# A change to a kernel

A Trainium2 kernel in raw Bass. Each change is traced through the code before it is run; then its result is given, and at the end why.

## The inputs

From the reference program:

~~~python
D_MODEL = 1024
BATCH = 1
SEQ = 256
DEPTH = 2
A_HEAD_DIM = 64
A_HEADS = D_MODEL // A_HEAD_DIM
DILATED_PAIRS = ((128, 1), (512, 4), (2048, 16))
DBLK = 128
MLA_HEADS = D_MODEL // 64
Q_RANK = 3 * D_MODEL // 8
KV_RANK = D_MODEL // 4
NOPE_DIM = 64
ROPE_DIM = 32
QK_DIM = NOPE_DIM + ROPE_DIM
V_DIM = 64
QBLK = 128
ROPE_THETA = 10000.0
N_EXPERTS = 64
N_GROUPS = 8
TOPK_GROUPS = 4
TOP_K = 6
EXPERT_DIM = D_MODEL // 4
SHARED_DIM = D_MODEL // 4
ROUTED_SCALE = 2.5
EXPERT_BLOCK = 256
NORM_EPS = 1e-6
kernel_name = 'yoco_dilated_mla_moe_adaln_block'
_drawn_inputs = setup_inputs
def setup_inputs(seed: int = 0) -> dict:
    key = jax.random.key(seed)
    ks = jax.random.split(key, 40)
    ctr = [0]
    def nxt():
        ctr[0] += 1
        return ks[ctr[0] - 1]
    f32 = jnp.float32
    D = D_MODEL
    n_a, n_b = _layer_split()
    def w(shape, fan_in, scale=1.0):
        return jax.random.normal(nxt(), shape, f32) * (scale * fan_in ** -0.5)
    def gain(shape):
        return 1.0 + 0.05 * jax.random.normal(nxt(), shape, f32)
    def small(shape, s):
        return s * jax.random.normal(nxt(), shape, f32)
    x = jax.random.normal(nxt(), (BATCH, SEQ, D), f32)
    c = jax.random.normal(nxt(), (BATCH, D), f32)
    pos = (jnp.arange(SEQ, dtype=jnp.int32)[None, :]
           + jax.random.randint(nxt(), (BATCH, 1), 0, 64, dtype=jnp.int32))
    return {
        'x': x, 'c': c, 'pos': pos,
        'ada_w': w((DEPTH, D, 6 * D), D, 0.5),
        'ada_b': small((DEPTH, 6 * D), 0.05),
        'norm1_g': gain((DEPTH, D)),
        'norm2_g': gain((DEPTH, D)),
        'a_w_qkv': w((n_a, D, 3 * A_HEADS * A_HEAD_DIM), D),
        'a_q_norm': gain((n_a, A_HEAD_DIM)),
        'a_k_norm': gain((n_a, A_HEAD_DIM)),
        'a_w_o': w((n_a, A_HEADS * A_HEAD_DIM, D), A_HEADS * A_HEAD_DIM),
        'kv_ada_w': w((D, 2 * D), D, 0.5),
        'kv_ada_b': small((2 * D,), 0.05),
        'kv_norm_g': gain((D,)),
        'kv_w_down': w((D, KV_RANK + ROPE_DIM), D),
        'kv_latent_norm': gain((KV_RANK,)),
        'kv_w_uk': w((KV_RANK, MLA_HEADS * NOPE_DIM), KV_RANK),
        'kv_w_uv': w((KV_RANK, MLA_HEADS * V_DIM), KV_RANK),
        'kv_k_norm': gain((QK_DIM,)),
        'b_w_dq': w((n_b, D, Q_RANK), D),
        'b_q_latent_norm': gain((n_b, Q_RANK)),
        'b_w_uq': w((n_b, Q_RANK, MLA_HEADS * QK_DIM), Q_RANK),
        'b_q_norm': gain((n_b, QK_DIM)),
        'b_w_o': w((n_b, MLA_HEADS * V_DIM, D), MLA_HEADS * V_DIM),
        'moe_w_router': w((DEPTH, D, N_EXPERTS), D),
        'moe_router_bias': small((DEPTH, N_EXPERTS), 0.01),
        'moe_w_gate_up': w((DEPTH, N_EXPERTS, D, 2 * EXPERT_DIM), D),
        'moe_w_down': w((DEPTH, N_EXPERTS, EXPERT_DIM, D), EXPERT_DIM),
        'moe_shared_gate_up': w((DEPTH, D, 2 * SHARED_DIM), D),
        'moe_shared_down': w((DEPTH, SHARED_DIM, D), SHARED_DIM),
    }
def setup_inputs(seed=0):
    import zlib
    import numpy as np
    out = dict(_drawn_inputs(seed))
    spreads = {}
    factors = {'kv_norm_g': 4.284,
     'kv_latent_norm': 3.358,
     'kv_k_norm': 5.584,
     'b_q_latent_norm': 4.97,
     'b_q_norm': 7.57}
    for name, (base, spread) in spreads.items():
        noise = np.random.default_rng([zlib.crc32(name.encode()), seed]).standard_normal(out[name].shape)
        drawn = base * np.exp(spread * noise) if base else spread * noise
        out[name] = __import__('jax').numpy.asarray(drawn.astype(out[name].dtype))
    for name, factor in factors.items():
        out[name] = (out[name] * factor).astype(out[name].dtype)
    return out
~~~

## The kernel

This version passes the check below. Parts that the changes do not touch are left out, as marked.

~~~python
from contextlib import ExitStack
import numpy as np
import concourse.bass as bass
from concourse import mybir
P = 128
F32 = mybir.dt.float32
F32R = mybir.dt.float32r
I32 = mybir.dt.int32
ALU = mybir.AluOpType
ACT = mybir.ActivationFunctionType
AX_X = mybir.AxisListType.X
N = 256
NT = N // P
D = 1024
KT = D // P
H = 16
HD = 64
QR = 384
KVR = 256
ROPE = 32
QK = HD + ROPE
QW = 4 * QK
E = 64
G = 8
TOPG = 4
TOPK = 6
FE = 256
ROUTED_SCALE = 2.5
THETA = 10000.0
EPS = 1e-6
C = 64
FIRST_ADA = 8
OVER = 24
ITEMS = E + OVER
ADA_COL = 256
MASKED = -1e30
PI = float(np.float32(3.1415925))
RING = 5
CH = 2048
SC = 3 * P
# ... lines 41 to 45 left out
NCONST = _at
# ... lines 47 to 52 left out
NROWS = _at
NROWS_B = NROWS - P
def constants():
    c = np.zeros((P, NCONST), np.float32)
    q = np.arange(P)[:, None]
    k = np.arange(P)[None, :]
    def put(name, value):
        c[:, CO[name][0]:CO[name][1]] = value
# ... lines 61 to 65 left out
    put("logcount", np.where((dist >= 0) & (seen > 0), np.log(np.maximum(seen, 1)), MASKED))
    put("causal", np.where(dist >= 0, 0.0, MASKED))
    put("slot1", np.arange(1, C + 1)[None, :])
    put("iota", np.arange(OVER)[None, :])
    put("inv", np.power(np.float32(THETA), -np.arange(ROPE // 2, dtype=np.float32) / (ROPE // 2))[None, :])
    put("row", q)
    put("eps", EPS)
    put("halfpi", np.pi / 2)
    return c
def build(nc: bass.Bass, t: dict, out: bass.AP):
    with ExitStack() as ctx:
        sems = {}
        def sem(name):
            if name not in sems:
                sems[name] = ctx.enter_context(nc.semaphore(name))
            return sems[name]
        def sb(name, shape, dt=F32, scope=ctx):
            return scope.enter_context(nc.sbuf_tensor(name, shape, dt))
        bank = [ctx.enter_context(nc.psum_tensor(f"bank{i}", [P, 512], F32)) for i in range(8)]
        x = sb("x", [P, NT, D])
        xn = sb("xn", [P, NT, D])
        hT = sb("hT", [P, KT, N])
        gate = sb("gate", [P, 2, D])
        ring = sb("ring", [P, RING, CH])
        w_gu = [sb(f"w_gu{u}", [P, KT, 2 * FE]) for u in range(2)]
        w_dn = [sb(f"w_dn{u}", [P, FE // P, D]) for u in range(2)]
        w_router = sb("w_router", [P, 2, KT, E])
        cst = sb("cst", [P, NCONST])
        vcol = sb("vcol", [P, NROWS])
        bias_row = sb("bias_row", [P, 2, E])
        ropeg = sb("ropeg", [P, 2, ROPE])
        pos_q = sb("pos_q", [P, NT], I32)
        pos_qf = sb("pos_qf", [P, NT])
        csilu = sb("csilu", [P, KT])
        ada_row = sb("ada_row", [P, 256])
        mod = sb("mod", [P, 2 * 48 + 16])
        amp = sb("amp", [P, 5, KT])
        qk_gain = sb("qk_gain", [P, 2])
        small = sb("small", [P, 64])
        eps_c = cst[:, CO["eps"][0]:CO["eps"][1]]
        def const(name, rows=P):
            return cst[0:rows, CO[name][0]:CO[name][1]]
        def col(name, i=0, n=1, rows=P):
            return vcol[0:rows, VR[name][0] + i:VR[name][0] + i + n]
        with ExitStack() as early:
            rows_a = sb("rows_a", [P, P], scope=early)
            rows_b = sb("rows_b", [P, P], scope=early)
            diag = sb("diag", [P, KT, P], scope=early)
            pos_k = sb("pos_k", [P, N], I32, scope=early)
            pos_kf = sb("pos_kf", [P, N], scope=early)
        with ExitStack() as att:
            qT = sb("qT", [P, H, N], scope=att)
            kT = sb("kT", [P, H, N], scope=att)
# ... lines 119 to 123 left out
            rsum = sb("rsum", [P, H, NT], scope=att)
            with ExitStack() as first:
                qkn = sb("qkn", [P, 3, NT * N], scope=first)
                sq = sb("sq", [P, 2, NT * N], scope=first)
                ssq = sb("ssq", [P, 8, 8], scope=first)
                srt = sb("srt", [P, 8, 8], scope=first)
                srs = sb("srs", [P, 8, 8], scope=first)
            with ExitStack() as heads:
                s_sb = sb("s_sb", [P, 4, SC], scope=heads)
                p_sb = sb("p_sb", [P, 4, SC], scope=heads)
                pT_sb = sb("pT_sb", [P, 4, SC], scope=heads)
            with ExitStack() as second:
                q_sb = sb("q_sb", [P, NT, H, QK], scope=second)
                k_sb = sb("k_sb", [P, NT, H, QK], scope=second)
                kpe = sb("kpe", [P, NT, ROPE], scope=second)
                flat_kT = kT[:, :, :].rearrange("p h n -> p (h n)")
                at = [0]
                def in_kT(*shape):
                    n = int(np.prod(shape))
                    v = flat_kT[:, at[0]:at[0] + n]
                    at[0] += n
                    names = "abcd"[:len(shape)]
                    return v.rearrange(f"p ({' '.join(names)}) -> p {' '.join(names)}", **dict(zip(names, shape)))
                lat_kv = in_kT(NT, KVR)
                lat_q = in_kT(NT, QR)
# ... lines 149 to 153 left out
            def hs_row(r):
                return hs_rs[:, r, :, :].rearrange("p t h -> p (t h)")
            hkvT = qT[:, 0:8, :]
        with ExitStack() as moe:
            h_tok = sb("h_tok", [P, NT, D], scope=moe)
            y_hi = sb("y_hi", [P, D], F32R, scope=moe)
# ... lines 160 to 163 left out
            selw = sb("selw", [P, NT, 2, C], scope=moe)
            xg = sb("xg", [P, KT, 2 * C], scope=moe)
            sg = sb("sg", [P, FE], scope=moe)
            hh = sb("hh", [P, FE], scope=moe)
            hhT = sb("hhT", [P, FE // P, 2 * C], scope=moe)
            sh_g = sb("sh_g", [P, FE // P, N], scope=moe)
            sh_h = sb("sh_h", [P, FE // P, N], scope=moe)
            slot_of = sb("slot_of", [P, NT, ITEMS + 2], scope=moe)
            w_of = sb("w_of", [P, NT, ITEMS + 2], scope=moe)
            score = sb("score", [P, NT, E], scope=moe)
            choice = sb("choice", [P, NT, E + 2], scope=moe)
            left = sb("left", [P, NT, E + 2], scope=moe)
            chosen = sb("chosen", [P, NT, E], scope=moe)
            gsort = sb("gsort", [P, NT, G, 8], scope=moe)
            gsc = sb("gsc", [P, NT, G + TOPG], scope=moe)
            gleft = sb("gleft", [P, NT, G + TOPG], scope=moe)
            gtop = sb("gtop", [P, NT, 8], scope=moe)
            gmask = sb("gmask", [P, NT, G], scope=moe)
            etop = sb("etop", [P, NT, 8], scope=moe)
            rden = sb("rden", [P, NT], scope=moe)
            rtT = sb("rtT", [E, 2, N], scope=moe)
            count = sb("count", [E, 4], scope=moe)
            flag = sb("flag", [E, 4], scope=moe)
            place = sb("place", [E, 4], scope=moe)
            onehot = sb("onehot", [E, 5, OVER], scope=moe)
            tab_f = sb("tab_f", [1, OVER + 1], scope=moe)
            tab_i = sb("tab_i", [1, OVER + 2], I32, scope=moe)
        junk = sb("junk", [P, D])
        def q_flat(ti):
            return q_sb[:, ti, :, :].rearrange("p h d -> p (h d)")
        def rows_loads():
            loads = []
            for name in ("ada_b", "norm1_g", "norm2_g", "kv_ada_b", "kv_norm_g", "c", "b_q_latent_norm", "kv_latent_norm"):
                r0, r1 = VR[name]
                src = t[name]
                if len(src.shape) == 2:
                    src = src.rearrange("l (k p) -> (l k) p", p=P)
                else:
                    src = src.rearrange("(k p) -> k p", p=P)
                tile, off = (rows_a, 0) if r0 < P else (rows_b, P)
                loads.append((tile[r0 - off:r1 - off, :], src))
            for name, n, reps in (("a_q_norm", HD, 2), ("a_k_norm", HD, 2), ("b_q_norm", QK, 1), ("kv_k_norm", QK, 1)):
                src = t[name] if len(t[name].shape) == 2 else t[name].rearrange("(a n) -> a n", a=1)
                r = VR[name][0] - P
                for rep in range(reps):
                    loads.append((rows_b[r:r + 1, rep * n:rep * n + n], src))
            return loads
        ROWS_IN = 16 * len(rows_loads())
        chunks = []
        def chunk(name, src, k, n):
            chunks.append((name, src, k, n))
        def by_rows(w):
            return w.rearrange("(k p) n -> p k n", p=P)
        def ada_chunk(n):
            src, j = (t["ada_w"][n // 24], n % 24) if n < 48 else (t["kv_ada_w"], n - 48)
            chunk(("ada", n), by_rows(src)[:, :, j * 256:(j + 1) * 256], KT, 256)
# ... lines 220 to 231 left out
        for l in range(2):
# ... lines 233 to 244 left out
            for j in range(4):
                chunk(("wo", l, j), wo[:, :, j * 256:(j + 1) * 256], KT, 256)
            sgu = by_rows(t["moe_shared_gate_up"][l])
            for j in range(2):
                chunk(("sgu", l, j), sgu[:, :, j * 256:(j + 1) * 256], KT, 256)
            chunk(("sdn", l, 0), by_rows(t["moe_shared_down"][l]), 2, D)
        number = {c[0]: i for i, c in enumerate(chunks)}
        def slot(name):
            i = number[name]
            _, _, k, n = chunks[i]
            return ring[:, i % RING, 0:k * n].rearrange("p (k n) -> p k n", k=k)
        def link(eng, ins):
            s = sem("chain_" + eng[0])
            eng[1] += 1
            ins.then_inc(s, 1)
            eng[2].wait_ge(s, eng[1])
        block = ctx.enter_context(nc.Block())
        @block.sync
        def _(sp):
            def load_chunks(names):
                for name in names:
                    i = number[name]
                    _, src, k, n = chunks[i]
                    if i >= RING:
                        sp.wait_ge(sem("chunk_used"), i - RING + 1)
                    sp.dma_start(slot(name), src).then_inc(sem(f"chunk_in{i % RING}"), 16)
            def expert_pair(l, i, e0, e1, first):
                for half in range(2):
                    if not first:
                        sp.wait_ge(sem(f"gu_done{l}"), 2 * i + half - 1)
                    for u, e in ((0, e0), (1, e1)):
                        ks = slice(half * KT // 2, (half + 1) * KT // 2)
                        sp.dma_start(w_gu[u][:, ks, :], gu_src[l](e)[:, ks, :]).then_inc(sem(f"gu_in{l}{half}"), 16)
                for u, e in ((0, e0), (1, e1)):
                    if not first:
                        sp.wait_ge(sem(f"down_done{l}"), 2 * i + u - 1)
                    sp.dma_start(w_dn[u][:, :, :], dn_src[l](e)).then_inc(sem(f"dn_in{l}{u}"), 16)
            gu_all = t["moe_w_gate_up"].rearrange("l e (k p) n -> l p e k n", p=P)
            dn_all = t["moe_w_down"].rearrange("l e (k p) n -> l p e k n", p=P)
            gu_src = [lambda e, l=l: gu_all[l][:, bass.ds(e, 1), :, :].rearrange("p e k n -> p (e k) n") for l in range(2)]
            dn_src = [lambda e, l=l: dn_all[l][:, bass.ds(e, 1), :, :].rearrange("p e k n -> p (e k) n") for l in range(2)]
            order = [c[0] for c in chunks]
            cut = [number[("sdn", 0, 0)] + 1, len(order)]
            done = 0
            for l in range(2):
                before_wo = number[("wo", l, 0)]
                if l == 0:
                    load_chunks(order[0:before_wo])
                    done = before_wo
                else:
                    sp.wait_ge(sem("x_new"), 2)
                expert_pair(l, 0, 0, 1, True)
                load_chunks(order[done:cut[l]])
                done = cut[l]
                if l == 0:
                    ahead = order[done:done + RING]
                with sp.Fori(1, E // 2) as i:
                    expert_pair(l, i, 2 * i, 2 * i + 1, False)
                sp.wait_ge(sem("table"), l + 1)
                trips = sp.value_load(tab_i[0:1, OVER:OVER + 1], min_val=E // 2, max_val=ITEMS // 2)
                with sp.If(trips > E // 2):
                    with sp.Fori(E // 2, trips) as i:
                        e0 = sp.value_load(tab_i[0:1, bass.ds(2 * i - E, 1)], min_val=0, max_val=E - 1)
                        e1 = sp.value_load(tab_i[0:1, bass.ds(2 * i - E + 1, 1)], min_val=0, max_val=E - 1)
                        expert_pair(l, i, e0, e1, False)
                if l == 0:
                    load_chunks(ahead)
                    done += RING
            sp.wait_ge(sem("x_new"), 4)
            sp.dma_start(out.rearrange("b (t p) d -> p (b t) d", p=P), x[:, :, :]).then_inc(sem("stored"), 16)
            sp.wait_ge(sem("stored"), 16)
        @block.tensor
        def _(pe):
            def use(name):
                i = number[name]
                pe.wait_ge(sem(f"chunk_in{i % RING}"), 16 * (i // RING + 1))
                return slot(name)
            def used(ins):
                ins.then_inc(sem("chunk_used"), 1)
            def mm(o, a, b, first, last):
                return nc.tensor.matmul(o, a, b, start=first, stop=last)
            def tr(o, a, rows=P):
                return nc.tensor.transpose(o, a, const("ident")[0:rows, 0:rows])
            def norm_transposes(n):
                pe.wait_ge(sem("xn_ready"), 2 * n + 2)
                for j in range(4):
                    for kk in range(2):
                        for ti in range(NT):
                            k = 2 * j + kk
                            last = tr(bank[j][:, kk * N + ti * P:kk * N + (ti + 1) * P], xn[:, ti, k * P:(k + 1) * P])
                    last.then_inc(sem("xT_ps"), 1)
                pe.wait_ge(sem("hT_dve"), 2 * (n + 1))
                pe.wait_ge(sem("hT_act"), 2 * (n + 1))
            ada_next = [0]
            def ada_columns():
                n = ada_next[0]
                pe.wait_ge(sem("row_sb"), n)
                for m in range(2):
                    c = ADA_COL + 2 * (n - 1) + m
                    last = mm(bank[7][:, c:c + 1], ada_row[:, m * P:(m + 1) * P], const("ones")[:, 0:1], True, True)
                return last
            def ada_step():
                if ada_next[0]:
                    ada_columns()
                w = use(("ada", ada_next[0]))
                for k in range(KT):
                    r = 32 * (k % 4)
                    last = mm(bank[7][r:r + 1, 0:256], csilu[:, k:k + 1], w[:, k, :], k < 4, k >= 4)
                used(last)
                ada_next[0] += 1
            def gates(l):
                for g in range(2):
                    pe.wait_ge(sem("diag"), 2 * l + g + 1)
                    for half in range(2):
                        b = bank[half]
                        mm(b[:, :], const("ones"), diag[:, 4 * half:4 * half + 4, :].rearrange("p k n -> p (k n)"), True, True)\
                            .then_inc(sem("gate_ps"), 1)
                    pe.wait_ge(sem("gate_sb"), 2 * (2 * l + g) + 2)
            def attention(l, q_of, k_of):
                heads, pairs = H * l, H // 2 * l
                def scores(g):
                    if g >= 2:
                        pe.wait_ge(sem("s_ready"), heads + 2 * g - 2)
                    for c0, c1, kn in ((0, P, P), (P, SC, N)):
                        for h in (2 * g, 2 * g + 1):
                            last = mm(bank[h % 4][:, c0:c1], q_of(h)[:, c0:c0 + P], k_of(h)[:, 0:kn], True, True)
                    last.then_inc(sem("s_ps"), 1)
                def p_transposes(h):
                    pe.wait_ge(sem("p_norm"), heads + h + 1)
                    if h >= 2:
                        pe.wait_ge(sem("pT_sb"), heads + h - 1)
                    for c in range(3):
                        last = tr(bank[4 + h % 2][:, c * P:(c + 1) * P], p_sb[:, h % 4, c * P:(c + 1) * P])
                    last.then_inc(sem("pT_ps"), 1)
                def values(g):
                    pe.wait_ge(sem("pT_sb"), heads + 2 * g + 2)
                    if g >= 1:
                        pe.wait_ge(sem("o_sb"), pairs + g)
                    for q, c, ti in ((0, 0, 0), (1, 1, 0), (1, 2, 1)):
                        for u, h in enumerate((2 * g, 2 * g + 1)):
                            last = mm(bank[6][u * HD:(u + 1) * HD, q * P:(q + 1) * P], v_sb[:, ti, h * HD:(h + 1) * HD],
                                      pT_sb[:, h % 4, c * P:(c + 1) * P], c < 2, c != 1)
                    last.then_inc(sem("o_ps"), 1)
# ... lines 388 to 402 left out
                for c in range(4):
                    w = use(("wo", l, c))
                    for ti in range(NT):
                        for k in range(KT):
                            last = mm(bank[4 + c][:, ti * N:(ti + 1) * N], hT[:, k, ti * P:(ti + 1) * P], w[:, k, :],
                                      k == 0, k == KT - 1)
                    used(last)
            def experts(l):
                for ti in range(NT):
                    for k in range(KT):
                        last = mm(bank[4][:, ti * E:(ti + 1) * E], hT[:, k, ti * P:(ti + 1) * P], w_router[:, l, k, :],
                                  k == 0, k == KT - 1)
                last.then_inc(sem("logits"), 1)
                for j in range(4):
                    ti, half = j // 2, j % 2
                    for k in range(4):
                        last = tr(bank[j][:, k * P:(k + 1) * P], hT[:, 4 * half + k, ti * P:(ti + 1) * P])
                    last.then_inc(sem("h_ps"), 1)
                def shared_gate_up(j):
                    w = use(("sgu", l, j))
                    for f in range(2):
                        for k in range(KT):
                            last = mm(bank[6 + j][:, f * N:(f + 1) * N], w[:, k, f * P:(f + 1) * P], hT[:, k, :],
                                      k == 0, k == KT - 1)
                    used(last)
                shared_gate_up(0)
                pe.wait_ge(sem("chosen"), l + 1)
                pe.wait_ge(sem("score"), l + 1)
                mm(bank[4][:, 0:E], const("tri"), chosen[:, 0, :], True, True)
                mm(bank[4][:, E:2 * E], const("ones"), chosen[:, 0, :], True, False)
                mm(bank[4][:, E:2 * E], const("tri"), chosen[:, 1, :], False, True).then_inc(sem("ranks"), 1)
                for ti in range(NT):
                    last = mm(bank[5][0:E, 0:1], chosen[:, ti, :], const("ones")[:, 0:1], ti == 0, ti == NT - 1)
                last.then_inc(sem("counts"), 1)
                shared_gate_up(1)
                pe.wait_ge(sem("flags"), l + 1)
                mm(bank[5][0:E, 4:7], const("tri")[0:E, 0:E], flag[:, 0:3], True, False)
                mm(bank[5][0:E, 5:7], const("ones")[0:E, 0:E], flag[:, 0:2], False, False)
                mm(bank[5][0:E, 6:7], const("ones")[0:E, 0:E], flag[:, 0:1], False, True)
                mm(bank[5][0:1, 8:9], flag[:, 3:4], const("ones")[0:E, 0:1], True, True).then_inc(sem("places"), 1)
                pe.wait_ge(sem("slots"), l + 1)
                pe.wait_ge(sem("sh_g"), l + 1)
# ... lines 445 to 449 left out
                pe.wait_ge(sem("sh_h"), l + 1)
                pe.wait_ge(sem("tabT"), l + 1)
                pe.wait_ge(sem("onehot"), l + 1)
                for ti in range(NT):
                    o = bank[7][:, ti * OVER:(ti + 1) * OVER]
                    for c in range(3):
                        mm(o, rtT[:, 0, ti * P:(ti + 1) * P], onehot[:, c, :], c == 0, False)
                    mm(o, const("ones")[0:E, :], onehot[:, 3, :], False, True)
                for ti in range(NT):
                    mm(bank[7][:, 64 + ti * OVER:64 + (ti + 1) * OVER], rtT[:, 1, ti * P:(ti + 1) * P], onehot[:, 4, :],
                       True, True)
                mm(bank[7][0:1, 128:128 + OVER], const("row")[0:E, :], onehot[:, 4, :], True, True)\
                    .then_inc(sem("over_ps"), 1)
                w = use(("sdn", l, 0))
                pe.wait_ge(sem("h_act"), 2 * l + 2)
                pe.wait_ge(sem("h_dve"), 2 * l + 2)
                for ti in range(NT):
                    for half in range(2):
                        for f in range(2):
                            last = nc.tensor.matmul(bank[2 * ti + half][:, :], sh_h[:, f, ti * P:(ti + 1) * P],
                                                    w[:, f, half * 512:(half + 1) * 512], start=f == 0, stop=False,
                                                    skip_group_check=True)
                used(last)
                pe.wait_ge(sem("table"), l + 1)
                def gate_up(p):
                    pe.wait_ge(sem(f"xg_ready{l}"), p + 1)
                    pe.wait_ge(sem(f"st_ready{l}"), p + 1)
                    for half in range(2):
                        pe.wait_ge(sem(f"gu_in{l}{half}"), 32 * p + 32)
                        for k in range(half * KT // 2, (half + 1) * KT // 2):
                            for u in range(2):
                                last = mm(bank[5][u * C:(u + 1) * C, :], xg[:, k, u * C:(u + 1) * C], w_gu[u][:, k, :],
                                          k == 0, k == KT - 1)
                        last.then_inc(sem(f"gu_done{l}"), 1)
                def scatter(count, stop):
                    pe.wait_ge(sem(f"y_act{l}"), 2 * count)
                    pe.wait_ge(sem(f"y_dve{l}"), count)
                    for ti in range(NT):
                        for half in range(2):
                            for y in (y_hi, y_lo):
                                last = nc.tensor.matmul(bank[2 * ti + half][:, :], st[:, ti * P:(ti + 1) * P],
                                                        y[:, half * 512:(half + 1) * 512], start=False,
                                                        stop=stop and y is y_lo, skip_group_check=True)
                    return last
                def gather(count):
                    pe.wait_ge(sem(f"sel_ready{l}"), count)
                    for k in range(KT):
                        b = bank[4 if k < 4 else 7]
                        for ti in range(NT):
                            last = mm(b[:, (k % 4) * P:(k % 4 + 1) * P], h_tok[:, ti, k * P:(k + 1) * P],
                                      sel[:, ti, :, :].rearrange("p u c -> p (u c)"), ti == 0, ti == NT - 1)
                    last.then_inc(sem(f"gath_done{l}"), 1)
                def middle(p):
                    pe.wait_ge(sem(f"hh_ready{l}"), p + 1)
                    for f in range(2):
                        last = tr(bank[6][:, f * P:(f + 1) * P], hh[:, f * P:(f + 1) * P])
                    last.then_inc(sem(f"hhT_done{l}"), 1)
                def weights_transposed(p):
                    pe.wait_ge(sem(f"selw_ready{l}"), p + 1)
                    for ti in range(NT):
                        last = tr(bank[5][:, ti * P:(ti + 1) * P], selw[:, ti, :, :].rearrange("p u c -> p (u c)"))
                    last.then_inc(sem(f"stT_done{l}"), 1)
                def down(p):
                    pe.wait_ge(sem(f"hhT_sb{l}"), p + 1)
                    for u in range(2):
                        pe.wait_ge(sem(f"dn_in{l}{u}"), 16 * p + 16)
                    for half in range(2):
                        if half == 1:
                            pe.wait_ge(sem(f"xg_ready{l}"), p + 2)
                        for f in range(2):
                            for u in range(2):
                                ins = mm(bank[6 + half][u * C:(u + 1) * C, :], hhT[:, f, u * C:(u + 1) * C],
                                         w_dn[u][:, f, half * 512:(half + 1) * 512], f == 0, f == 1)
                                if half == 1 and f == 1:
                                    ins.then_inc(sem(f"down_done{l}"), 1)
                gather(1)
                trips = pe.value_load(tab_i[0:1, OVER:OVER + 1], min_val=E // 2, max_val=ITEMS // 2)
                with pe.Fori(0, trips) as p:
                    gate_up(p)
                    scatter(p + 1, False)
                    middle(p)
                    gather(p + 2)
                    weights_transposed(p)
                    down(p)
                scatter(trips + 1, True).then_inc(sem("routed"), 1)
            pe.wait_ge(sem("rows_in"), ROWS_IN)
            pe.wait_ge(sem("const_in"), 16)
            tr(bank[7][:, 0:P], rows_a[:, :])
            nc.tensor.transpose(bank[7][:, P:NROWS], rows_b[0:NROWS_B, :], const("ident")[0:NROWS_B, 0:NROWS_B])\
                .then_inc(sem("vcol_ps"), 1)
            pe.wait_ge(sem("csilu"), 1)
            for n in range(FIRST_ADA):
                ada_step()
            ada_columns().then_inc(sem("ada_ps"), 1)
            norm_transposes(0)
            def qk_transposes(c):
                pe.wait_ge(sem("qkv_sb"), c + 1)
                if c >= 2:
                    pe.wait_ge(sem("qkT_sb"), c - 1)
                for b2 in range(2):
                    for ti in range(NT):
                        last = tr(bank[4 + c % 2][:, b2 * N + ti * P:b2 * N + (ti + 1) * P],
                                  qkn[:, c % 3, ti * N + b2 * P:ti * N + (b2 + 1) * P])
                last.then_inc(sem("qkT_ps"), 1)
            for c in range(12):
                w = use(("qkv", 0, c))
                if c >= 4:
                    pe.wait_ge(sem("qkv_sb"), c - 3)
                for ti in range(NT):
                    for k in range(KT):
                        last = mm(bank[c % 4][:, ti * N:(ti + 1) * N], hT[:, k, ti * P:(ti + 1) * P], w[:, k, :],
                                  k == 0, k == KT - 1)
                used(last)
# ... lines 563 to 567 left out
            pe.wait_ge(sem("qkT_sb"), 8)
            pair = lambda tt: (lambda h: tt[HD * (h % 2):HD * (h % 2) + HD, h // 2, :])
            attention(0, pair(qT), pair(kT))
            norm_transposes(1)
            experts(0)
            norm_transposes(2)
            for i, (name, b, n) in enumerate(((("kvd", 1, 0), 4, KVR), (("kvd", 1, 1), 5, ROPE), (("dq", 1, 0), 6, 256),
                                              (("dq", 1, 1), 7, QR - 256))):
                w = use(name)
                src = hkvT if name[0] == "kvd" else hT
                for ti in range(NT):
                    for k in range(KT):
                        last = mm(bank[b][:, ti * n:(ti + 1) * n], src[:, k, ti * P:(ti + 1) * P], w[:, k, :],
                                  k == 0, k == KT - 1)
                used(last)
# ... lines 583 to 587 left out
            def up(name, src, kn, n, banks):
                w = use(name)
                for ti in range(NT):
                    for half, b in enumerate(banks[ti]):
                        for k in range(kn):
                            last = mm(bank[b][:, 0:n], src[:, k, ti * P:(ti + 1) * P], w[:, k, half * n:(half + 1) * n],
                                      k == 0, k == kn - 1)
                used(last)
# ... lines 596 to 616 left out
            for g in range(8):
                pe.wait_ge(sem("qk_norm"), g // 2 + 2)
                for side, (src, b) in enumerate(((q_sb, 0), (k_sb, 2))):
                    if g >= 2:
                        pe.wait_ge(sem("mT_act" if side == 0 else "mT_dve"), g - 1)
# ... lines 622 to 634 left out
        def _(act):
            A = ["act", 0, act]
            def after(name):
                act.wait_ge(sem("chunk_used"), number[name] + 1)
            def copy(o, i, **kw):
                return nc.scalar.activation(o, i, ACT.Copy, **kw)
            act.dma_start(x[:, :, :], t["x"].rearrange("b (t p) d -> p (b t) d", p=P)).then_inc(sem("x_in"), 16)
            act.dma_start(cst[:, :], t["consts"]).then_inc(sem("const_in"), 16)
# ... lines 643 to 652 left out
            act.dma_start(pos_k[:, :], t["pos"].broadcast_to([P, N])).then_inc(sem("small_in"), 16)
            act.dma_start(pos_q[:, :], t["pos"].rearrange("b (t p) -> p (b t)", p=P), allow_slow_non_contiguous=True).then_inc(sem("small_in"), 16)
            act.wait_ge(sem("vcol"), 1)
            nc.scalar.activation(csilu[:, :], col("c", 0, 8), ACT.Silu).then_inc(sem("csilu"), 1)
            def ada_rows(n):
                after(("ada", n))
                copy(ada_row[:, :], bank[7][:, 0:256]).then_inc(sem("row_sb"), 1)
            def gates(l):
                for g in range(2):
                    if l == 1 and g == 0:
                        act.wait_ge(sem("x_new"), 2)
                    for half in range(2):
                        act.wait_ge(sem("gate_ps"), 2 * (2 * l + g) + half + 1)
                        copy(gate[:, g, half * 512:(half + 1) * 512], bank[half][:, :]).then_inc(sem("gate_sb"), 1)
            def norm(n, outs):
                if n == 0:
                    act.wait_ge(sem("x_in"), 16)
                else:
                    act.wait_ge(sem("x_new"), n)
                for ti in range(NT):
                    link(A, nc.scalar.activation(junk[:, :], x[:, ti, :], ACT.Square, accum_out=small[:, ti:ti + 1]))
# ... lines 674 to 684 left out
            def attention(l):
                heads, pairs = H * l, H // 2 * l
                for g in range(H // 2 + 3):
# ... lines 688 to 705 left out
                    if g >= 3:
                        act.wait_ge(sem("o_ps"), pairs + g - 2)
                        copy(hT[:, g - 3, :], bank[6][:, 0:N]).then_inc(sem("o_sb"), 1)
                gates(l)
            def experts(l):
# ... lines 711 to 719 left out
                def gathered(count):
                    act.wait_ge(sem(f"gath_done{l}"), count)
                    for b, k in ((7, 4), (4, 0)):
                        last = copy(xg[:, k:k + 4, :].rearrange("p k c -> p (k c)"), bank[b][:, :])
                    last.then_inc(sem(f"xg_ready{l}"), 1)
# ... lines 725 to 727 left out
                with act.Fori(0, trips) as p:
                    act.wait_ge(sem(f"gu_done{l}"), 2 * p + 2)
                    nc.scalar.activation(sg[:, :], bank[5][:, 0:FE], ACT.Silu).then_inc(sem(f"silu_done{l}"), 1)
                    gathered(p + 2)
                    act.wait_ge(sem(f"st_ready{l}"), p + 2)
                    act.wait_ge(sem(f"down_done{l}"), 2 * p + 2)
                    for half in range(2):
                        copy(y_hi[:, half * 512:(half + 1) * 512], bank[6 + half][:, :], scale=w_slot[:, :])\
# ... lines 736 to 797 left out
            def qk_root(n):
                act.wait_ge(sem("qk_ss"), n + 1)
                r = slice(0, 32) if n == 0 else slice(8 * n - 8, 8 * n)
                nc.scalar.activation(hs_row(3 if n == 0 else 2)[:, r], hs_row(1 if n == 0 else 0)[:, r], ACT.Sqrt, bias=eps_c,
                                     scale=1.0 / QK).then_inc(sem("qk_rt"), 1)
# ... lines 803 to 824 left out
        def _(dve):
            V = ["dve", 0, dve]
            v = nc.vector
            def after(name):
                dve.wait_ge(sem("chunk_used"), number[name] + 1)
            def flat(a):
                return a.rearrange("p a b -> p (a b)")
# ... lines 832 to 842 left out
            def modulation(biases, amps):
                for (b0, bn, bias) in biases:
                    last = v.tensor_tensor(mod[:, b0:b0 + bn], bank[7][:, ADA_COL + b0:ADA_COL + b0 + bn], bias, ALU.add)
                link(V, last)
                for a, s0, g in amps:
                    last = v.scalar_tensor_tensor(out=amp[:, a, :], in0=mod[:, s0:s0 + 8], scalar=1.0, in1=g, op0=ALU.add,
                                                  op1=ALU.mult)
                last.then_inc(sem("amp"), 1)
# ... lines 851 to 853 left out
            def gate_diagonal(l, g):
                s0 = 48 * l + (16 if g == 0 else 40)
                if 2 * l + g:
                    dve.wait_ge(sem("gate_ps"), 2 * (2 * l + g))
                v.tensor_tensor(diag[:, :, :], const("ident").unsqueeze(1).broadcast_to([P, KT, P]),
                                mod[:, s0:s0 + 8].unsqueeze(2).broadcast_to([P, KT, P]), ALU.mult)\
                    .then_inc(sem("diag"), 1)
# ... lines 861 to 874 left out
            def attention(l):
# ... lines 876 to 915 left out
                for c in range(4):
# ... lines 917 to 921 left out
                    ins = v.tensor_tensor(xs, xs, gj, ALU.add)
                ins.then_inc(sem("x_new"), 1)
                dve.wait_ge(sem("x_new"), 2 * l + 1)
            def experts(l):
                big = 1e30
# ... lines 927 to 978 left out
                def of_pair(table, p):
                    return table[:, :, bass.ds(2 * p, 2)].unsqueeze(3).broadcast_to([P, NT, 2, C])
                def select(p):
                    v.tensor_tensor(sel[:, :, :, :], slot1, of_pair(slot_of, p), ALU.is_equal)\
                        .then_inc(sem(f"sel_ready{l}"), 1)
# ... lines 984 to 1012 left out
                with dve.Fori(0, trips) as p:
# ... lines 1014 to 1019 left out
                    dve.wait_ge(sem(f"silu_done{l}"), p + 1)
                    v.tensor_tensor(hh[:, :], sg[:, :], bank[5][:, FE:2 * FE], ALU.mult).then_inc(sem(f"hh_ready{l}"), 1)
                    dve.wait_ge(sem(f"hhT_done{l}"), p + 1)
                    v.tensor_copy(flat(hhT[:, :, :]), bank[6][:, 0:FE]).then_inc(sem(f"hhT_sb{l}"), 1)
                    dve.wait_ge(sem(f"stT_done{l}"), p + 1)
                    v.tensor_reduce(w_slot[:, :], bank[5][:, 0:N], AX_X, ALU.add)
                    v.tensor_scalar(st[:, :], bank[5][:, 0:N], 0.0, None, ALU.is_gt).then_inc(sem(f"st_ready{l}"), 1)
                    dve.wait_ge(sem(f"st_ready{l}"), p + 2)
                    for half in range(2):
# ... lines 1029 to 1034 left out
                for ti in range(NT):
                    for half in range(2):
                        c = slice(half * 512, (half + 1) * 512)
                        link(V, v.tensor_tensor(junk[:, c], bank[2 * ti + half][:, :], gate[:, 1, c], ALU.mult))
                        ins = v.tensor_tensor(x[:, ti, c], x[:, ti, c], junk[:, c], ALU.add)
                ins.then_inc(sem("x_new"), 1)
                dve.wait_ge(sem("x_new"), 2 * l + 2)
            norm(0, ((0, 0, hT),))
            v.tensor_scalar(negrel[:, 0:P], pos_kf[:, 0:P], pos_qf[:, 0:1], None, ALU.subtract)
# ... lines 1044 to 1092 left out
            def rotate(a, b, s, c, shape):
                names = "abc"[:len(shape) - 1]
                sizes = dict(zip(names, shape[1:]))
                r = [rt[:, n, 0:int(np.prod(shape[1:]))].rearrange(f"p ({' '.join(names)}) -> p {' '.join(names)}", **sizes)
                     for n in range(4)]
                for n, (m, f) in enumerate(((a, c), (b, s), (a, s), (b, c))):
                    last = v.tensor_tensor(r[n], m, f, ALU.mult)
                link(V, last)
                v.tensor_tensor(a, r[0], r[1], ALU.subtract)
                link(V, v.tensor_tensor(b, r[2], r[3], ALU.add))
# ... lines 1103 to 1113 left out
            def q_norm(j):
                dve.wait_ge(sem("qk_rt"), j + 2)
                r = slice(8 * j, 8 * j + 8)
                link(V, v.reciprocal(hs_row(4)[:, r], hs_row(2)[:, r]))
                qj = q_sb[:, :, 4 * j:4 * j + 4, :]
                v.tensor_tensor(qj, qj, hs_row(4)[:, r].rearrange("p (t h) -> p t h", t=NT).unsqueeze(3)
                                .broadcast_to([P, NT, 4, QK]), ALU.mult).then_inc(sem("qk_norm"), 1)
            def k_norm():
                dve.wait_ge(sem("qk_rt"), 1)
                link(V, v.reciprocal(hs_row(5), hs_row(3)))
                for ti in range(NT):
                    kn = k_sb[:, ti, :, 0:HD]
                    v.tensor_tensor(kn, kn, hs_rs[:, 5, ti, :].unsqueeze(2).broadcast_to([P, H, HD]), ALU.mult)
                    last = v.tensor_tensor(k_sb[:, ti, :, HD:QK], kpe[:, ti:ti + 1, :].broadcast_to([P, H, ROPE]),
                                           hs_rs[:, 5, ti, :].unsqueeze(2).broadcast_to([P, H, ROPE]), ALU.mult)
                last.then_inc(sem("qk_norm"), 1)
# ... lines 1130 to 1156 left out
        def _(pool):
            nc.gpsimd.memset(rows_b[:, :], 0.0).then_inc(sem("rows_zero"), 1)
_INS = ["x", "c", "pos", "ada_w", "ada_b", "norm1_g", "norm2_g", "a_w_qkv", "a_q_norm", "a_k_norm", "a_w_o", "kv_ada_w",
# ... lines 1160 to 1162 left out
def kernel(**inputs):
# ... lines 1164 to 1167 left out
    for name in _INS + ["consts"]:
        a = np.ascontiguousarray(constants() if name == "consts" else inputs[name])
        arrays[f"in_{name}"] = a
        tensors[name] = nc.dram_tensor(f"in_{name}", a.shape, mybir.dt.from_np(a.dtype), kind="ExternalInput").ap()
    out = nc.dram_tensor("out", (1, N, D), F32, kind="ExternalOutput").ap()
# ... lines 1173 to 1176 left out
~~~

## The check

Each version is built for the chip and then run in the instruction-level simulator with its race detector on. The run must end, and the outputs must be finite and agree with the reference within bounds. A version can fail by a data race, a semaphore race, a deadlock, NaN or inf, wrong values, a read of memory that it has not written, or a refusal by the build. The simulator fills memory that was never written with NaN and refuses most reads of bytes that still belong to an earlier tile.

## Change 1, to the kernel above

~~~diff
--- before.py
+++ after.py
@@ -87,8 +87,9 @@
         hT = sb("hT", [P, KT, N])
         gate = sb("gate", [P, 2, D])
         ring = sb("ring", [P, RING, CH])
-        w_gu = [sb(f"w_gu{u}", [P, KT, 2 * FE]) for u in range(2)]
-        w_dn = [sb(f"w_dn{u}", [P, FE // P, D]) for u in range(2)]
+        w_gu_0 = [sb(f"w_gu_0{u}", [P, KT, 2 * FE]) for u in range(2)]
+        w_dn_0 = [sb(f"w_dn_0{u}", [P, FE // P, D]) for u in range(2)]
+        w_dn_1 = [xn, hT[:, :, :].rearrange("p (f a) n -> p f (a n)", f=FE // P)]
         w_router = sb("w_router", [P, 2, KT, E])
         cst = sb("cst", [P, NCONST])
         vcol = sb("vcol", [P, NROWS])
@@ -188,9 +189,9 @@
             onehot = sb("onehot", [E, 5, OVER], scope=moe)
             tab_f = sb("tab_f", [1, OVER + 1], scope=moe)
             tab_i = sb("tab_i", [1, OVER + 2], I32, scope=moe)
+            w_gu_1 = [sb(f"w_gu_1{u}", [P, KT, 2 * FE], scope=moe) for u in range(2)]
+        w_gu, w_dn = [w_gu_0, w_gu_1], [w_dn_0, w_dn_1]
         junk = sb("junk", [P, D])
-        def q_flat(ti):
-            return q_sb[:, ti, :, :].rearrange("p h d -> p (h d)")
         def rows_loads():
             loads = []
             for name in ("ada_b", "norm1_g", "norm2_g", "kv_ada_b", "kv_norm_g", "c", "b_q_latent_norm", "kv_latent_norm"):
@@ -268,17 +269,19 @@
                     if i >= RING:
                         sp.wait_ge(sem("chunk_used"), i - RING + 1)
                     sp.dma_start(slot(name), src).then_inc(sem(f"chunk_in{i % RING}"), 16)
-            def expert_pair(l, i, e0, e1, first):
+            def pair_loads(l, i, which, e0, e1, last_user):
                 for half in range(2):
-                    if not first:
-                        sp.wait_ge(sem(f"gu_done{l}"), 2 * i + half - 1)
+                    if last_user is not None:
+                        sp.wait_ge(sem(f"gu_done{l}"), 2 * last_user + 1 + half)
                     for u, e in ((0, e0), (1, e1)):
                         ks = slice(half * KT // 2, (half + 1) * KT // 2)
-                        sp.dma_start(w_gu[u][:, ks, :], gu_src[l](e)[:, ks, :]).then_inc(sem(f"gu_in{l}{half}"), 16)
+                        sp.dma_start(w_gu[which][u][:, ks, :], gu_src[l](e)[:, ks, :]).then_inc(sem(f"gu_in{l}{half}"), 16)
+                if which == 1 and last_user is None:
+                    sp.wait_ge(sem("chunk_used"), number[("sgu", l, 1)] + 1)
                 for u, e in ((0, e0), (1, e1)):
-                    if not first:
-                        sp.wait_ge(sem(f"down_done{l}"), 2 * i + u - 1)
-                    sp.dma_start(w_dn[u][:, :, :], dn_src[l](e)).then_inc(sem(f"dn_in{l}{u}"), 16)
+                    if last_user is not None:
+                        sp.wait_ge(sem(f"down_done{l}"), 2 * last_user + 1 + u)
+                    sp.dma_start(w_dn[which][u][:, :, :], dn_src[l](e)).then_inc(sem(f"dn_in{l}{u}"), 16)
             gu_all = t["moe_w_gate_up"].rearrange("l e (k p) n -> l p e k n", p=P)
             dn_all = t["moe_w_down"].rearrange("l e (k p) n -> l p e k n", p=P)
             gu_src = [lambda e, l=l: gu_all[l][:, bass.ds(e, 1), :, :].rearrange("p e k n -> p (e k) n") for l in range(2)]
@@ -293,20 +296,27 @@
                     done = before_wo
                 else:
                     sp.wait_ge(sem("x_new"), 2)
-                expert_pair(l, 0, 0, 1, True)
+                pair_loads(l, 0, 0, 0, 1, None)
                 load_chunks(order[done:cut[l]])
                 done = cut[l]
                 if l == 0:
                     ahead = order[done:done + RING]
-                with sp.Fori(1, E // 2) as i:
-                    expert_pair(l, i, 2 * i, 2 * i + 1, False)
+                sp.wait_ge(sem("x_new"), 2 * l + 1)
+                pair_loads(l, 1, 1, 2, 3, None)
+                with sp.Fori(1, E // 4) as d:
+                    pair_loads(l, 2 * d, 0, 4 * d, 4 * d + 1, 2 * d - 2)
+                    pair_loads(l, 2 * d + 1, 1, 4 * d + 2, 4 * d + 3, 2 * d - 1)
                 sp.wait_ge(sem("table"), l + 1)
                 trips = sp.value_load(tab_i[0:1, OVER:OVER + 1], min_val=E // 2, max_val=ITEMS // 2)
+                def overflow(i, n, last_user):
+                    e0 = sp.value_load(tab_i[0:1, bass.ds(n, 1)], min_val=0, max_val=E - 1)
+                    e1 = sp.value_load(tab_i[0:1, bass.ds(n + 1, 1)], min_val=0, max_val=E - 1)
+                    pair_loads(l, i, 0, e0, e1, last_user)
                 with sp.If(trips > E // 2):
-                    with sp.Fori(E // 2, trips) as i:
-                        e0 = sp.value_load(tab_i[0:1, bass.ds(2 * i - E, 1)], min_val=0, max_val=E - 1)
-                        e1 = sp.value_load(tab_i[0:1, bass.ds(2 * i - E + 1, 1)], min_val=0, max_val=E - 1)
-                        expert_pair(l, i, e0, e1, False)
+                    overflow(E // 2, 0, E // 2 - 2)
+                with sp.If(trips > E // 2 + 1):
+                    with sp.Fori(E // 2 + 1, trips) as i:
+                        overflow(i, 2 * i - E, i - 1)
                 if l == 0:
                     load_chunks(ahead)
                     done += RING
@@ -471,7 +481,7 @@
                                                     skip_group_check=True)
                 used(last)
                 pe.wait_ge(sem("table"), l + 1)
-                def gate_up(p):
+                def gate_up(p, w_gu):
                     pe.wait_ge(sem(f"xg_ready{l}"), p + 1)
                     pe.wait_ge(sem(f"st_ready{l}"), p + 1)
                     for half in range(2):
@@ -509,7 +519,7 @@
                     for ti in range(NT):
                         last = tr(bank[5][:, ti * P:(ti + 1) * P], selw[:, ti, :, :].rearrange("p u c -> p (u c)"))
                     last.then_inc(sem(f"stT_done{l}"), 1)
-                def down(p):
+                def down(p, w_dn):
                     pe.wait_ge(sem(f"hhT_sb{l}"), p + 1)
                     for u in range(2):
                         pe.wait_ge(sem(f"dn_in{l}{u}"), 16 * p + 16)
@@ -524,13 +534,19 @@
                                     ins.then_inc(sem(f"down_done{l}"), 1)
                 gather(1)
                 trips = pe.value_load(tab_i[0:1, OVER:OVER + 1], min_val=E // 2, max_val=ITEMS // 2)
-                with pe.Fori(0, trips) as p:
-                    gate_up(p)
+                def pair(p, w_gu, w_dn):
+                    gate_up(p, w_gu)
                     scatter(p + 1, False)
                     middle(p)
                     gather(p + 2)
                     weights_transposed(p)
-                    down(p)
+                    down(p, w_dn)
+                with pe.Fori(0, E // 4) as d:
+                    pair(2 * d, w_gu[0], w_dn[0])
+                    pair(2 * d + 1, w_gu[1], w_dn[1])
+                with pe.If(trips > E // 2):
+                    with pe.Fori(E // 2, trips) as p:
+                        pair(p, w_gu[0], w_dn[0])
                 scatter(trips + 1, True).then_inc(sem("routed"), 1)
             pe.wait_ge(sem("rows_in"), ROWS_IN)
             pe.wait_ge(sem("const_in"), 16)
~~~

### Trace

1. The diff, hunk by hunk.
 - Allocation: `w_gu`/`w_dn` become `w_gu_0`/`w_dn_0`, same shapes. `w_dn_1` is a view list over `xn` and `hT`.
 - moe scope: adds `w_gu_1`, 2 × [P, 8, 512] F32. The lists `w_gu`, `w_dn` are now indexed by set. `q_flat` is deleted.
 - sync: `expert_pair` becomes `pair_loads(l, i, which, e0, e1, last_user)`. It still increments `gu_in{l}{half}` and `dn_in{l}{u}`, and adds a wait on `chunk_used`.
 - sync body: adds a wait `x_new >= 2 * l + 1`, pair 1 up front, a loop over two pairs per trip, and overflow always into set 0.
 - tensor: `gate_up`, `down` and the trip loop take the set as an argument.

2. Shapes. `xn` is [P, 2, 1024], which equals `w_dn_0[u]`. `hT` [P, 8, 256] under `"p (f a) n -> p f (a n)"` with f=2 gives [P, 2, 1024] from contiguous bytes. Both work as `w_dn[u][:, f, half * 512:(half + 1) * 512]`. As matmul moving operands they sit in SBUF as F32, as `w_dn_0` does.

3. Space. From x to w_router the persistent buffers come to 32768 + 40960 + 32768 + 16384 + 4096 = 126976 bytes, unchanged. The remaining persistent ones are about 8 KB, with the `cst` width left out. The old moe scope is about 37.9 KB with lines 160-163 taken from their uses. `w_gu_1` adds 32768, for a total near 206 KB of the about 212,800 bytes usable. The constants' width is not printed, so the total cannot be formed exactly. No overflow is shown.

4. `q_flat`: no printed line calls it. Attention and norm are partly left out, so this stays unsettled and carries no weight.

5. Does `w_gu_1` overwrite live attention data? It lies past the old moe buffers, over the att region. Its first load in layer 0 follows `sp.wait_ge(sem("x_new"), 2 * l + 1)`, so `x_new >= 1`. That increment comes after DVE has consumed the wo products, hence after PE's score and value matmuls and ACT's copies of `bank[6]`. In layer 1 the wait is 3. Between the layers, PE's last read of `w_gu_1` (pair 31) precedes `routed`, which precedes `x_new` = 2. Any att tile meant to survive layer 0's MoE would have to appear in the left-out lines 119 to 123; no printed line shows one.

6. Do loads into `xn` and `hT` overtake their readers? Pair 1 waits `chunk_used >= number[("sgu", l, 1)] + 1`. PE's `shared_gate_up(1)` is the last reader of `hT`; router matmuls, the h transposes and `norm_transposes` come earlier on the same in-order engine. `norm_transposes` also covers `xn`. The next norm's writes come after `x_new` 2, past every `down`. This closes.

7. Can that new wait hang? SP has already issued `load_chunks(order[done:cut[l]])`, which includes sgu and sdn, before waiting. With RING = 5, sdn needs an earlier wo chunk used, and PE supplies that without any pair-1 data. No cycle.

8. Slot-reuse counts. Pair 2 (d=1) has `last_user` 0: `gu_done >= 1` for half 0 and 2 for half 1. PE increments once per half, so pair 0 gives 1 and 2. Pair 31 has `last_user` 29: 59 and 60. The first overflow pair, 32, uses set 0 with `last_user` 30: 61 and 62. Pair 33 has 32: 65 and 66. `down_done` rises by 2 per pair, and 2·last_user + 1 + u matches it. Reuse of each weight buffer is ordered after its reader.

9. PE's order: d = 0 runs pairs 0 and 1, d = 15 runs 30 and 31, then overflow runs in set 0. This matches SP's sets. The bodies keep p as the running number, so `32 * p + 32` and `16 * p + 16` keep their values.

10. What identifies the arriving pair? PE waits `gu_in{l}{half} >= 32 * p + 32`, one semaphore per half, shared by both sets. In the old code pair i was issued only after `gu_done >= 2 * i + half - 1`, i.e. after PE had waited for pair i-1's full 32 and used it. So at most one pair per semaphore was in flight, and a value of 32(p+1) could come only from pairs 0..p.

11. Now the gate is `last_user` = i - 2 for pairs 2 to 32, and nothing for pair 1. Run half 0 in layer 0: pair 0 issues two DMAs, +16 each. Pair 1 is issued after `x_new >= 1`, but nothing in that chain waits on `gu_in00`; the first wait on it is PE's in `gate_up(0)`. So on paper pair 0's u=1 transfer may still be in flight while a pair-1 transfer adds 16. PE's wait for 32 can be met by one DMA of each pair.

12. Is it only a formality for pair 0, which has a long head start? Take a middle trip. PE finishes half 0 of pair 0, `gu_done0` = 1. SP issues pair 2 into set 0 while pair 1's two DMAs may be outstanding; `gu_in00` is at 32. Pair 1's u=0 gives 48, and pair 2's u=0 gives 64. PE's wait `32 * 1 + 32` = 64 passes with `w_gu_1[1]` half 0 not landed. So different increments satisfy the wait.

13. Does issuing all of them from the SP queue order them? The Trainium skill's DMA page says no: completion is not FIFO per issuing engine, and two DMAs in flight that share a semaphore let the later one's early engine completions fill the count. It asks for one semaphore per in-flight slot. The ring follows that with `chunk_in{i % RING}`; `gu_in` and `dn_in` do not carry `which`.

14. `dn_in{l}{u}` has the same shape. Pair 1's load follows the `chunk_used` wait, and PE first waits on `dn_in` in `down(0)`, later than sgu. Pair 0's 16 and pair 1's 16 are unordered, and PE's wait for 16 can be met by a mixture of their per-engine increments.

15. Ranking. Aliasing, reuse counts and PE order close. The shared arrival semaphores do not: the missing order exists on every schedule, from the first trip, and the wait is met by increments of different pairs. The consequence on memory would be PE reading weights still being written, so a data-race report is the alternative. The ambiguous wait itself is the first thing a detector should meet. The forecast is a semaphore race on `gu_in`.

Verdict before the run: it fails with a semaphore race (chance of passing: 8 in 100).

### Result

The version failed with a semaphore race.

~~~text
SemaphoreRace: PE (I-2264) waits for semaphore $106 gu_in00 >= 64, which can be met by SP (I-204) (incremented it to 48), SP (I-205) (incremented it to 64) and also by SP (I-231) (incremented it to 80), SP (I-238) (incremented it to 96): on hardware the wait may pass after either.
~~~

## Trying a fix

Step 12 found it: PE's wait for 64 on `gu_in00` is pair 1's; increments to 48 and 64 are likely pair 1's loads, 80 and 96 pair 2's. Each set needs its own arrival semaphore and count; step 14's `dn_in` has the same slip and is mended too.

~~~diff
--- before.py
+++ after.py
@@ -276,5 +276,5 @@
                     for u, e in ((0, e0), (1, e1)):
                         ks = slice(half * KT // 2, (half + 1) * KT // 2)
-                        sp.dma_start(w_gu[which][u][:, ks, :], gu_src[l](e)[:, ks, :]).then_inc(sem(f"gu_in{l}{half}"), 16)
+                        sp.dma_start(w_gu[which][u][:, ks, :], gu_src[l](e)[:, ks, :]).then_inc(sem(f"gu_in{l}{half}{which}"), 16)
                 if which == 1 and last_user is None:
                     sp.wait_ge(sem("chunk_used"), number[("sgu", l, 1)] + 1)
@@ -282,5 +282,5 @@
                     if last_user is not None:
                         sp.wait_ge(sem(f"down_done{l}"), 2 * last_user + 1 + u)
-                    sp.dma_start(w_dn[which][u][:, :, :], dn_src[l](e)).then_inc(sem(f"dn_in{l}{u}"), 16)
+                    sp.dma_start(w_dn[which][u][:, :, :], dn_src[l](e)).then_inc(sem(f"dn_in{l}{u}{which}"), 16)
             gu_all = t["moe_w_gate_up"].rearrange("l e (k p) n -> l p e k n", p=P)
             dn_all = t["moe_w_down"].rearrange("l e (k p) n -> l p e k n", p=P)
@@ -482,9 +482,9 @@
                 used(last)
                 pe.wait_ge(sem("table"), l + 1)
-                def gate_up(p, w_gu):
+                def gate_up(p, n, which, w_gu):
                     pe.wait_ge(sem(f"xg_ready{l}"), p + 1)
                     pe.wait_ge(sem(f"st_ready{l}"), p + 1)
                     for half in range(2):
-                        pe.wait_ge(sem(f"gu_in{l}{half}"), 32 * p + 32)
+                        pe.wait_ge(sem(f"gu_in{l}{half}{which}"), 32 * n + 32)
                         for k in range(half * KT // 2, (half + 1) * KT // 2):
                             for u in range(2):
@@ -520,8 +520,8 @@
                         last = tr(bank[5][:, ti * P:(ti + 1) * P], selw[:, ti, :, :].rearrange("p u c -> p (u c)"))
                     last.then_inc(sem(f"stT_done{l}"), 1)
-                def down(p, w_dn):
+                def down(p, n, which, w_dn):
                     pe.wait_ge(sem(f"hhT_sb{l}"), p + 1)
                     for u in range(2):
-                        pe.wait_ge(sem(f"dn_in{l}{u}"), 16 * p + 16)
+                        pe.wait_ge(sem(f"dn_in{l}{u}{which}"), 16 * n + 16)
                     for half in range(2):
                         if half == 1:
@@ -535,17 +535,17 @@
                 gather(1)
                 trips = pe.value_load(tab_i[0:1, OVER:OVER + 1], min_val=E // 2, max_val=ITEMS // 2)
-                def pair(p, w_gu, w_dn):
-                    gate_up(p, w_gu)
+                def pair(p, n, which):
+                    gate_up(p, n, which, w_gu[which])
                     scatter(p + 1, False)
                     middle(p)
                     gather(p + 2)
                     weights_transposed(p)
-                    down(p, w_dn)
+                    down(p, n, which, w_dn[which])
                 with pe.Fori(0, E // 4) as d:
-                    pair(2 * d, w_gu[0], w_dn[0])
-                    pair(2 * d + 1, w_gu[1], w_dn[1])
+                    pair(2 * d, d, 0)
+                    pair(2 * d + 1, d, 1)
                 with pe.If(trips > E // 2):
                     with pe.Fori(E // 2, trips) as p:
-                        pair(p, w_gu[0], w_dn[0])
+                        pair(p, p - E // 4, 0)
                 scatter(trips + 1, True).then_inc(sem("routed"), 1)
             pe.wait_ge(sem("rows_in"), ROWS_IN)
~~~

Each set is reloaded only after `gu_done` or `down_done` of its last user, hence after PE's full wait on that set's semaphore. Counts are 32(d+1) and 16(d+1) in both sets; overflow pair 32 is set 0's seventeenth, so n = 16. Eight more semaphores are needed. A hidden race of `w_gu_1`, `xn` or `hT` with a left-out line remains possible, but the printed ordering makes it unlikely. Chance of passing: 86 in 100.

The patched version passed the check.

The run confirms that arrival semaphores per set, with counts per set, remove the race with both weight sets and the early loads kept; the patched version was not run on a chip. It cures the fault, adds no wait and gives up no overlap, only eight semaphores. The `dn_in` half was not run alone, so that run does not prove it was needed. "likely pair 1's" and "80 and 96 pair 2's" hold by the arithmetic of 16 per transfer.

## Why change 1 failed

The rule is the Trainium skill's DMA page: DMAs in flight that share a semaphore can fill each other's count, and it asks for one semaphore per in-flight slot. A chip could read stale weights; the page reports such stale reads in one test program on trn2.

In the kernel before the change, the wait `2 * i + half - 1` held each half of pair i back until PE had waited for that half of pair i-1 and used it, so each `gu_in` semaphore had one pair at a time in flight.

The trace in hindsight. The trace reached the real cause. Step 12 decided it, and step 13 supplied the rule. Recounted, steps 11 and 14 go too far.

Both make the same claim for pairs 0 and 1, at the wait for 32 on `gu_in00` and the wait for 16 on `dn_in`. PE meets both in pair 0, before the refused wait, and the message names neither. For pairs 0 and 1 the claim is false. SP queues pair 0 before the `wo` chunks, all of them 128-partition loads on all 16 DMA engines. PE awaits each `wo` chunk in full before `x_new` reaches 1, and only then does SP issue pair 1. By the Trainium skill's DMA page a semaphore increment lands only after every earlier write from its DMA engine, so pair 0 has landed by then. The `dn_in` semaphores do have the fault, but from pairs 1 and 2 on.

Step 12's conclusion holds, but its count by whole transfers does not. By the same rule, pair 2's increment from one DMA engine lands after pair 1's writes and increments from that engine, so pair 2's first transfer cannot add its full 16 before pair 1's second has landed. What can fill the 64 is a mixture: faster engines add pair 2's increments while slower engines still owe pair 1's.

The failing build reached the simulator, which settles that step 3's buffers fit and that step 4's removed `q_flat` was not needed, both resting partly on left-out lines. Step 5 also rested on left-out lines; the patched version met no fault there.

To carry over. When a second buffer set lets loads run one more pair ahead, check whether both sets still count arrivals on one semaphore: a cumulative wait identifies its pair only if the later loads' increments are ordered after that wait, or after the increments that it counts.
